# A change to a kernel

A Trainium2 kernel in raw Bass. Each change is traced through the code before it is run; then its result is given, and at the end why.

## The inputs

From the reference program:

~~~python
D_MODEL = 1024
BATCH = 1
SEQ = 512
DEPTH = 1
RET_HEADS = 4
RET_QK_DIM = 128
RET_V_DIM = 256
RET_CHUNK = 128
RET_QK_WIDTH = RET_HEADS * RET_QK_DIM
RET_V_WIDTH = RET_HEADS * RET_V_DIM
ROPE_BASE = 10000.0
SGU_GROUPS = 4
SGU_GROUP_DIM = 256
SGU_CHUNK = 128
SGU_WIDTH = SGU_GROUPS * SGU_GROUP_DIM
IN_WIDTHS = (RET_QK_WIDTH, RET_QK_WIDTH, RET_V_WIDTH, RET_V_WIDTH, SGU_WIDTH, SGU_WIDTH, D_MODEL, D_MODEL)
IN_WIDTH = 7168
IN_SPLITS = (512, 1024, 2048, 3072, 4096, 5120, 6144)
PEER_HEADS = 8
PEER_N_KEYS = 128
PEER_N_EXPERTS = PEER_N_KEYS * PEER_N_KEYS
PEER_KEY_DIM = 256
PEER_HALF = PEER_KEY_DIM // 2
PEER_TOPK = 16
PEER_TOKEN_BLOCK = 128
N_MOD = 6
EPS = 1e-6
_first_inputs = first_inputs
_narrow_inputs = first_inputs
CHUNK = 64
GDN_HEADS = 4
GDN_DK = 128
GDN_DV = 128
CONV_W = 4
GLA_HEADS = 4
GLA_DK = 64
GLA_DV = 128
GLA_RANK = 16
GLA_NORMALIZER = 16.0
HGRN_HEADS = 4
HGRN_EXPAND = 128
HGRN_DV = 128
LB_FLOOR = 1e-30
N_EXPERTS = 16
N_GROUPS = 4
def setup_inputs(seed=0):
    out = dict(first_inputs(seed))
    for name, value in second_inputs(seed + 1).items():
        if name != "x":
            out[name + "_2"] = value
    for name, value in third_inputs(seed + 2).items():
        if name != "x":
            out[name + "_3"] = value
    return out
def setup_inputs(seed=0):
    import zlib
    import numpy as np
    out = dict(_drawn_inputs(seed))
    spreads = {}
    factors = {}
    for name, (base, spread) in spreads.items():
        noise = np.random.default_rng([zlib.crc32(name.encode()), seed]).standard_normal(out[name].shape)
        drawn = base * np.exp(spread * noise) if base else spread * noise
        out[name] = __import__('jax').numpy.asarray(drawn.astype(out[name].dtype))
    for name, factor in factors.items():
        out[name] = (out[name] * factor).astype(out[name].dtype)
    return out
~~~

## The kernel

This version passes the check below. Parts that the changes do not touch are left out, as marked.

~~~python
from collections import namedtuple
from contextlib import ExitStack, contextmanager
from itertools import count
import numpy as np
import concourse.bass as bass
from concourse import mybir
F32 = mybir.dt.float32
U32 = mybir.dt.uint32
F32R = mybir.dt.float32r
ACT = mybir.ActivationFunctionType
ALU = mybir.AluOpType
AX = mybir.AxisListType
# ... lines 13 to 53 left out
    cut = w[:, lo:lo + width].rearrange("(k p) n -> p k n", p=P)
# ... lines 55 to 124 left out
def advance(steps, number):
    for _ in range(number):
        next(steps, None)
def project(nc, core, name, xT, runs, kt=KD, loads=(), beside=None, aside=None, after=None, deferred=False, begun=False):
# ... lines 129 to 136 left out
    with stage(nc, name, "free0", "free1", "convolved", "loaded", "first_run", "var_ready", "root_ready", *aside_signals, *after_signals) as (
# ... lines 138 to 154 left out
        def _(pe):
            if aside_pe is not None:
                aside_pe(pe, lambda t: bank(1 - base % 2, t), *aside_sems)
            for (_, number, layout, _), first in zip(runs, firsts):
                for _, turn, odd, c in pairs(pe, first, number):
# ... lines 160 to 162 left out
                    for half in range(2):
# ... lines 164 to 168 left out
                        for t in range(count):
                            for k in range(k2):
# ... lines 171 to 175 left out
                                elif layout == "feature":
# ... lines 177 to 188 left out
        def _(dve):
# ... lines 190 to 198 left out
            if aside_pe is not None:
                steps = aside_dve(lambda t: bank(1 - base % 2, t))(dve, *aside_sems)
                advance(steps, 1)
                dve.drain().then_inc(free[1 - base % 2], 1)
            for n, ((_, number, _, how), first) in enumerate(zip(runs, firsts)):
# ... lines 204 to 206 left out
                for j, _, odd, c in pairs(dve, first, number):
# ... lines 208 to 213 left out
                    if lines_first and not under_way:
                        advance(steps, 2)
                    if under_way and start > 2 * c + 2:
                        pass
                    elif not deferred or c + 1 < core.taken:
                        split_piece(nc, core, dve, c + 1, 0)
                    advance(steps, 2 if not lines_first else 0)
# ... lines 221 to 227 left out
                    advance(steps, 0 if lines_first and under_way else 2)
# ... lines 229 to 232 left out
                    for t in range(NT):
# ... lines 234 to 237 left out
                        elif how[0] == "mul":
# ... lines 239 to 249 left out
        def _(act):
            convs = 0
            steps = aside_act(act, *aside_sems) if aside_act is not None else iter(())
            for (_, number, layout, how), first in zip(runs, firsts):
# ... lines 254 to 256 left out
                for j, _, odd, c in pairs(act, first, number):
# ... lines 258 to 282 left out
                    if isinstance(c, int):
                        advance(steps, 1)
# ... lines 285 to 294 left out
class Pace:
    def __init__(self, part, eng, sems):
        self.steps, self.done = part(eng, *sems) if part is not None else iter(()), 0
    def until(self, number):
        advance(self.steps, number - self.done)
# ... lines 300 to 326 left out
def project_along(nc, core, name, xT, runs, banks, side, kt=KD):
# ... lines 328 to 334 left out
    with stage(nc, name, "freed", *[f"stashed{n}" for n in range(NT if stashing else 0)], "evacuated", "cast", "loaded", *side.signals) as (block, freed, *sems):
# ... lines 336 to 342 left out
        def _(pe):
            pace = Pace(side.pe, pe, sems)
            for i, (c, _, (_, _, layout, _)) in enumerate(chunks):
                for g, (t, half) in enumerate(paired):
# ... lines 347 to 364 left out
                    elif t == NT - 1:
# ... lines 366 to 545 left out
def closing(nc, core, name, src, yT, how, x, h, eps, rms, gain, shift, loads=(), rows=()):
# ... lines 547 to 554 left out
    with stage(nc, name, "loaded", "rows_loaded", "turned", "raised", "lowered", "summed", "var_ready", "root_ready", "cast", "normed", "transposed", "copied") as (
# ... lines 556 to 564 left out
        def _(pe):
# ... lines 566 to 573 left out
            def group(t, j, half):
# ... lines 575 to 584 left out
                elif t == NT - 1:
# ... lines 586 to 1139 left out
            copy(act, t, turned, copied)
            yield
    def pool_part(pool, loaded, masked, mixer_loaded, var_ready, root_ready, normed, mixed, gated, turned, copied, cleared):
        pool.dma_start(mixer[:], d["sgu_w_t"]).then_inc(mixer_loaded, 16)
        pool.wait_ge(mixer_loaded, 16)
        nc.gpsimd.affine_select(out=mixer[:], in_=mixer[:], compare_op=ALU.is_ge, fill=0.0, base=0,
                                pattern=[[0, SGU_GROUPS], [1, P]], channel_multiplier=-1).then_inc(masked, 1)
        inverse_root(nc, core, pool, mv[:, :, 1:2], 1e-6, var_ready, root_ready)
        yield
    def dve_part(dve, loaded, masked, mixer_loaded, var_ready, root_ready, normed, mixed, gated, turned, copied, cleared):
        def gate(t):
            dve.wait_ge(mixed, t + 1)
            for g in range(SGU_GROUPS):
                at = slice(g * SGU_DIM, (g + 1) * SGU_DIM)
                done = nc.vector.scalar_tensor_tensor(u[:, t, at], mixed_at(t, g), mixer_b[:, g:g + 1], u[:, t, at], ALU.add, ALU.mult)
            done.then_inc(gated, 1)
        row_stats(nc, core, dve, sv, mv, D, NT)
        dve.drain().then_inc(var_ready, 1)
        yield
        dve.wait_ge(root_ready, 2)
        dve.wait_ge(loaded, 16 * len(loads))
        for t in range(NT):
            nc.vector.tensor_scalar(sv(t), sv(t), mv[:, t, 0:1], mv[:, t, 1:2], ALU.subtract, ALU.mult)
            dve.drain()
            nc.vector.tensor_tensor(sv(t), sv(t), core.row_a[:], ALU.mult)
            dve.drain()
            nc.vector.tensor_tensor(sv(t), sv(t), core.row_b[:], ALU.add).then_inc(normed, 1)
            yield
            if t:
                gate(t - 1)
                yield
        gate(NT - 1)
        yield
        for t in range(NT):
            rest(dve, t, copied, cleared)
            yield
    return Side(("masked", "mixer_loaded", "var_ready", "root_ready", "normed", "mixed", "gated", "turned", "copied", "cleared"), SPATIAL_ORDER,
                pe_part, act_part, dve_part, pool_part, loads)
def first_mixer(nc, core, d, mod, c_col):
    with buffers(nc, a=[P, NT, D], b=[P, NT, D], c=[P, NT, D]) as (a, b, c):
        features = lambda buf: buf[:].rearrange("p t (q n) -> p (t q) n", n=SEQ)
        token_major = d["x"].rearrange("b (t p) f -> p (b t) f", p=P)
        yT = over(nc, core.h, "yT_high", [P, KD, SEQ], F32R), over(nc, b, "yT_low", [P, KD, SEQ], F32R)
        project(nc, core, "in_qkv", core.hT, [("qk", 1, "token", ("act", ACT.Copy, columns(a))),
                                              ("qk", 1, "token", ("act", ACT.Copy, lambda t, j: columns(a)(t, 1))),
                                              ("v", 2, "token", ("act", ACT.Copy, columns(b)))], aside=other_rows(nc, core, d, mod, c_col), begun=True)
        with buffers(nc, cosine=[P, NT, 64], sine=[P, NT, 64]) as (cosine, sine):
            project_along(nc, core, "retain", core.hT, [("g_ret", 2, "token", ("act", ACT.Silu, columns(core.x)))], (6, 7),
                          retention(nc, core, d, mod, a, b, core.h, features(c), a, cosine, sine))
        project_along(nc, core, "in_gate_a", core.hT, [("gate_a", 2, "token", ("act", ACT.Sigmoid, columns(c)))], (0, 1, 2, 3),
                      retention_features(nc, core, d, mod, a, core.x, yT))
        project(nc, core, "ret_out", yT, [("ret_out", 2, "token", ("mul", columns(c), columns(a)))])
        project(nc, core, "in_usv", core.hT, [("u", 2, "token", ("act", ACT.Gelu, columns(c))),
                                              ("sv", 2, "token", ("act", ACT.Gelu, columns(b)))])
        with buffers(nc, mixer=[P, SGU_GROUPS, P], mixer_b=[P, SGU_GROUPS]) as (mixer, mixer_b):
            project_along(nc, core, "in_gate_b", core.hT, [("gate_b", 2, "token", ("act", ACT.Sigmoid, columns(core.x)))], (0, 1, 2, 3),
                          spatial(nc, core, d, c, b, yT, mixer, mixer_b))
        project(nc, core, "sgu_out", yT, [("sgu_out", 2, "token", ("mad", columns(core.x), columns(a)))])
        closing(nc, core, "out1", a, (over(nc, c, "mergedT_high", [P, KD, SEQ], F32R), yT[1]), ("mad", lambda j: mod[:, 2, j * BANK:(j + 1) * BANK]),
                core.x, core.h, 1e-6, True, mod[:, 4, :], mod[:, 3, :], loads=[(core.x[:], token_major)])
PEER_HEADS, PEER_KEYS, TOPK = 8, 128, 16
PICKS = PEER_HEADS * TOPK
PAIRS = 2 * PEER_HEADS
LOWEST = -3.0e38
def top8_first(nc, dve, n, values, spare, top, index):
    for g in range(n):
        nc.vector.max(top[:, g, 0:8], values(g))
    dve.drain()
    for g in range(n):
        nc.vector.max_index(index[:, g, 0:8], top[:, g, 0:8], values(g))
        nc.vector.match_replace(spare(g), top[:, g, 0:8], values(g), LOWEST)
    dve.drain()
def top8_second(nc, dve, n, spare, top, index):
    for g in range(n):
        nc.vector.max(top[:, g, 8:16], spare(g))
    dve.drain()
    for g in range(n):
        nc.vector.max_index(index[:, g, 8:16], top[:, g, 8:16], spare(g))
    dve.drain()
UNITS = 4
# ... lines 1220 to 1229 stand in the diff
ROOT_PICKS = (24, 40)
def square_sum(nc, scratch, x, out):
    return nc.vector.tensor_tensor_reduce(out=scratch, in0=x, in1=x, scale=1.0, scalar=0.0, op0=ALU.mult, op1=ALU.add, accum_out=out)
def root_of_squares(nc, core, pool, v, squared, done, number):
    pool.wait_ge(squared, number + 1)
    nc.gpsimd.tensor_scalar(v, v, 1.0 / D, 1e-6, ALU.mult, ALU.add).then_inc(done, 1)
    pool.wait_ge(done, 4 * number + 1)
    nc.gpsimd.tensor_tensor(v, v, core.minus_half[:, 0, :], ALU.pow).then_inc(done, 1)
def root_of_variance(nc, core, pool, v, done, number):
    nc.gpsimd.tensor_scalar(v, v, 1e-5, None, ALU.add).then_inc(done, 1)
    pool.wait_ge(done, 2 * number + 1)
    nc.gpsimd.tensor_tensor(v, v, core.minus_half[:, 0, :], ALU.pow).then_inc(done, 1)
def leave(nc, core, first_g, gain, shift):
    t, h = NT - 1, core.h
    mv = core.mv[:, t, :]
    x_rows, h_rows = [buf[:, t, :].rearrange("p (a b) -> p a b", a=KD) for buf in (core.x, h)]
    plan_splits(core, 2 * core.taken + 1)
    with stage(nc, "leave", "squared", "var_ready", "root_ready", "normed", "transposed", "copied", "cast", "lowered") as (
            block, squared, var_ready, root_ready, normed, transposed, copied, cast, lowered):
        @block.sync
        def _(sp):
            load_ahead(core, sp, core.splits + 2)
        @block.gpsimd
        def _(pool):
            root_of_squares(nc, core, pool, mv[:, 1:2], squared, root_ready, 0)
            pool.wait_ge(var_ready, 1)
            root_of_variance(nc, core, pool, mv[:, 1:2], root_ready, 1)
        @block.tensor
        def _(pe):
            def warm(bank):
                for _ in range(WARMING):
                    nc.tensor.matmul(core.ps[:, bank, :], core.ones[:], core.x[:, 0, 0:BANK], start=True, stop=True)
            for n in range(t):
                transpose_tile(nc, core, n, KD, h, transposed)
            warm(2 * t)
            pe.wait_ge(normed, 1)
            transpose_tile(nc, core, t, KD, h, transposed)
            pe.wait_ge(lowered, 1)
            warm(0)
        @block.scalar
        def _(act):
            for n in range(2 * NT):
                if n == 2 * t:
                    cast_piece(nc, core, act, core.taken, 0).then_inc(cast, 1)
                act.wait_ge(transposed, n + 1)
                nc.scalar.copy(core.hT[0][transposed_bank(KD, n)], transposed_view(core, n)).then_inc(copied, 1)
        @block.vector
        def _(dve):
            def lower(n):
                at = transposed_bank(KD, n)
                dve.wait_ge(copied, n + 1)
                return nc.vector.tensor_tensor(core.hT[1][at], transposed_view(core, n), core.hT[0][at].bitcast(F32), ALU.subtract)
            square_sum(nc, h[:, t, :], core.x[:, t, :], mv[:, 1:2]).then_inc(squared, 1)
            lower(0).then_inc(lowered, 1)
            dve.wait_ge(root_ready, 2)
            nc.vector.scalar_tensor_tensor(x_rows, x_rows, mv[:, 1:2], first_g, ALU.mult, ALU.mult)
            dve.drain()
            row_stats(nc, core, dve, lambda g: core.x[:, t, :], core.mv[:, t:t + 1, :], D, 1, 2 * t)
            dve.drain().then_inc(var_ready, 1)
            nc.vector.scalar_tensor_tensor(h_rows, x_rows, mv[:, 0:1], gain, ALU.subtract, ALU.mult)
            dve.wait_ge(root_ready, 4)
            dve.drain()
            nc.vector.scalar_tensor_tensor(h_rows, h_rows, mv[:, 1:2], shift, ALU.mult, ALU.add).then_inc(normed, 1)
            for n in range(1, 2 * t):
                lower(n)
            low_piece(nc, core, dve, core.taken, 0, cast, 1)
            lower(2 * t)
            lower(2 * t + 1)
def peer(nc, core, d, mod):
    H, K, Q = UNIT_HEADS, TOPK, UNIT_PICKS
    rows = d["peer_uv"]
    gate2, product_tmp = mod[:, 5, :], mod[:, 4, :]
    first = take(core, "peer_q", UNITS)
    start = plan_splits(core, 2 * core.taken)
    total_picks = NT * PICKS
    slot_of = list(EARLY_ORDER)
    slot_of += range(4, SLOTS_UV)
    while len(slot_of) < total_picks:
        slot_of.append(slot_of[len(slot_of) - SLOTS_UV])
    turn_of = [slot_of[:n].count(slot_of[n]) for n in range(total_picks)]
    last_of = [max([m for m in range(n) if slot_of[m] == slot_of[n]], default=None) for n in range(total_picks)]
    with buffers(nc, qT=[P, PAIRS, SEQ], keysT=[P, PAIRS, PEER_KEYS], scores_even=[P, PAIRS, PEER_KEYS],
                 expert=([P, NT, PICKS], U32), sub_s=[P, UNIT_PAIRS, K], sub_i=([P, UNIT_PAIRS, K], U32), sub_f=[P, UNIT_PAIRS, K],
                 top_i=([P, H, K], U32), digit=([P, Q], U32), digit_f=[P, Q], key_f=[P, 2, Q], steps=[P, K],
                 total=[P, H], gates=[P, 2, PEER_HEADS, K], score=[P, PICKS], weight=[P, PICKS]) as (
            qT, keysT, scores_even, expert, sub_s, sub_i, sub_f, top_i, digit, digit_f, key_f, steps, total, gates, score, weight):
        with stage(nc, "peer", "keys_loaded", "queried", "kept", "turned", "cast", "steps_ready", "evacuated", "projected", "key_scored", "copied", "read", "shifted",
                      "raised", "routed", "dotted", "activated", "taken_early", "weighted", "used_slot", "summed", "added", "rows_loaded", "squared", "var_ready", "root_ready",
                      *[f"arrived{b}" for b in range(SLOTS_UV)]) as (
                    block, keys_loaded, queried, kept, turned, cast, steps_ready, evacuated, projected, key_scored, copied, read, shifted, raised, routed,
                    dotted, activated, taken_early, weighted, used_slot, summed, added, rows_loaded, squared, var_ready, root_ready, *arrived):
            in_mod = over(nc, mod, "slots_mod", [P, 2, 2 * D])
            in_rows = over(nc, core.row_a, "slots_rows", [P, 1, 2 * D])
            in_ring = over(nc, core.high, "slots_ring", [P, 4, 2 * D])
            in_features = over(nc, core.hT_whole, "slots_features", [P, 4, 2 * D])
            scores_odd = over(nc, core.hT_whole, "scores_odd", [P, PAIRS, PEER_KEYS])
            in_raw = over(nc, core.raw, "slots_raw", [P, 2, 2 * D])
            slots = [in_mod[:, 0], in_mod[:, 1], in_rows[:, 0], in_raw[:, 0], in_raw[:, 1], in_ring[:, 0], in_ring[:, 2], in_features[:, 2],
                     in_ring[:, 1], in_ring[:, 3], in_features[:, 1], in_features[:, 3]]
            room = core.tmp[:].rearrange("p a n -> p (a n)")
            spare_keys = room[:, 0:512].rearrange("p (g n) -> p g n", g=UNIT_PAIRS)
            sums = room[:, 512:1024].rearrange("p (h n) -> p h n", h=H)
            spare_sums = room[:, 1024:1536].rearrange("p (h n) -> p h n", h=H)
            diagonal = room[:, 1536:2048].rearrange("p (b n) -> p b n", b=DIAGONALS)
            cand = sums.rearrange("p h (i j) -> p h i j", i=K)
            key_scores = lambda t: (scores_even, scores_odd)[t % 2]
            first_g, gain, shift = qT[:, 0:KD, 0:P], qT[:, KD:2 * KD, 0:P], qT[:, 0:KD, P:2 * P]
            query = room[:, 1536:2048]
            banks = lambda t: [core.ps[:, 4 + 2 * (t % 2) + q, :] for q in range(2)]
            @block.sync
            def _(sp):
                sp.dma_start(keysT[:], d["sub_keys_t"]).then_inc(keys_loaded, 16)
                load_ahead(core, sp, core.splits)
                sp.wait_ge(key_scored, 2 * UNITS)
                for buf, vec in ((first_g, d["final_g"]), (gain, d["ln0_g_2"]), (shift, d["ln0_b_2"])):
                    sp.dma_start(buf, vec.partition_broadcast(P).rearrange("p (a b) -> p a b", a=KD)).then_inc(rows_loaded, 16)
            @block.gpsimd
            def _(pool):
                nc.gpsimd.iota(steps[:], pattern=[[1, K]], base=0, channel_multiplier=0,
                               allow_small_or_imprecise_dtypes=True).then_inc(steps_ready, 1)
                for n in range(total_picks):
# ... lines 1351 to 1363 stand in the diff
                    elif last_of[n] is not None:
                        pool.wait_ge(used_slot, last_of[n] - EARLY + 1)
                    nc.gpsimd.indirect_dma_start(
                        out=slots[slot_of[n]], out_offset=None, in_=rows,
                        in_offset=bass.IndirectOffsetOnAxis(ap=expert[:, t, i:i + 1], axis=0),
                    ).then_inc(arrived[slot_of[n]], 16)
                    if t and i == ROOT_PICKS[0]:
                        root_of_squares(nc, core, pool, core.mv[:, t - 1, 1:2], squared, root_ready, t - 1)
                    elif t and i == ROOT_PICKS[1]:
                        pool.wait_ge(var_ready, t)
                        root_of_variance(nc, core, pool, core.mv[:, t - 1, 1:2], root_ready, 2 * t - 1)
            @block.tensor
            def _(pe):
                def score_unit(t, j, bank):
                    for g in range(UNIT_PAIRS):
                        mm = nc.tensor.matmul(core.ps[:, bank, g * P:(g + 1) * P], qT[:, UNIT_PAIRS * j + g, t * P:(t + 1) * P],
                                              keysT[:, UNIT_PAIRS * j + g, :], start=True, stop=True)
                    mm.then_inc(key_scored, 1)
                def query_first(half):
                    pe.wait_ge(core.split[half], first + 1)
                    w = weights(core, half, P, KD // 2, BANK)
                    for k in range(KD // 2):
                        kk = half * KD // 2 + k
                        mm = product(nc, core.ps[:, 4, :], halves(core.hT, kk, slice(0, P)), [v[:, k, :] for v in w], kk == 0, kk == KD - 1)
                    return mm
                def query_rest(f, half, ks):
                    w = weights(core, half, P, KD // 2, BANK)
                    for k in ks:
                        kk = half * KD // 2 + k
                        mm = product(nc, core.ps[:, f, 0:SEQ - P], [v[:, k, f * P:(f + 1) * P] for v in w],
                                     halves(core.hT, kk, slice(P, SEQ)), kk == 0, kk == KD - 1)
                    return mm
                query_first(0)
                query_first(1).then_inc(queried, 1)
                query_rest(0, 0, range(0, 2))
                pe.wait_ge(kept, 1)
                for f in range(4):
                    mm = nc.tensor.transpose(core.ps[:, 5, f * P:(f + 1) * P], query[:, f * P:(f + 1) * P], core.ident[:])
                mm.then_inc(turned, 1)
                query_rest(0, 0, range(2, KD // 2))
                pe.wait_ge(keys_loaded, 16)
                pe.wait_ge(kept, 2)
                score_unit(0, 0, 6)
                for f in range(1, 4):
                    mm = query_rest(f, 0, range(KD // 2))
                mm.then_inc(core.used, 1)
                for f in range(4):
                    query_rest(f, 1, range(KD // 2)).then_inc(core.products, 1)
                for j in range(1, UNITS):
                    c = first + j
                    for half in range(2):
                        pe.wait_ge(core.split[half], c + 1)
                        w = weights(core, half, P, KD // 2, BANK)
                        for f in range(4):
                            if half == 0:
                                pe.wait_ge(evacuated, 4 * (j - 1) + f + 1)
                            for k in range(KD // 2):
                                kk = half * KD // 2 + k
                                mm = product(nc, core.ps[:, f, :], [v[:, k, f * P:(f + 1) * P] for v in w],
                                             halves(core.hT, kk, slice(None)), kk == 0, kk == KD - 1)
                            if half == 1:
                                mm.then_inc(core.products, 1)
                            if half == 0 and f == 3:
                                mm.then_inc(core.used, 1)
                            if half == 0 and f == 0 and j >= 2:
                                if j == 3:
                                    pe.wait_ge(copied, 1)
                                pe.wait_ge(evacuated, 4 * j)
                                score_unit(0, j - 1, 6 + (j - 1) % 2)
                pe.drain().then_inc(projected, 1)
                pe.wait_ge(evacuated, 4 * UNITS)
                pe.wait_ge(copied, 2)
                score_unit(0, UNITS - 1, 7)
                for t in range(NT):
                    if t + 1 < NT:
                        if t:
                            pe.wait_ge(copied, UNITS * (t + 1))
                        for j in range(UNITS):
                            score_unit(t + 1, j, j)
                    if t == 1:
                        pe.wait_ge(copied, UNITS)
                    if t >= 2:
                        pe.wait_ge(added, t - 1)
                    for i in range(0 if t else EARLY, PICKS):
                        n = t * PICKS + i
                        pe.wait_ge(weighted, n - EARLY + 1)
                        for q in range(2):
                            mm = nc.tensor.matmul(banks(t)[q], diagonal[:, n % DIAGONALS, :],
                                                  slots[slot_of[n]][:, D + q * BANK:D + (q + 1) * BANK], start=i == (0 if t else EARLY), stop=i == PICKS - 1)
# ... lines 1453 to 1455 left out
            def _(dve):
# ... lines 1457 to 1474 left out
                def route(m):
                    t, j = divmod(m, UNITS)
# ... lines 1477 to 1526 left out
                    nc.vector.tensor_reduce(total[:], top, AX.X, ALU.add)
                    dve.drain()
                    nc.vector.reciprocal(total[:], total[:])
                    dve.drain()
                    nc.vector.tensor_tensor(top, top, total[:].unsqueeze(2).to_broadcast([P, H, K]), ALU.mult)
                    yield
                    dve.drain()
                def weigh(n):
                    t, i = divmod(n, PICKS)
                    dve.wait_ge(activated, n + 1)
                    if n >= EARLY + DIAGONALS:
                        dve.wait_ge(used_slot, n - EARLY - DIAGONALS + 1)
                    gate = gates[:, t % 2].rearrange("p h k -> p (h k)")[:, i:i + 1]
                    nc.vector.tensor_scalar(diagonal[:, n % DIAGONALS, :], core.ident[:], weight[:, i:i + 1], gate,
                                            ALU.mult, ALU.mult).then_inc(weighted, 1)
                def dot(n):
                    t, i = divmod(n, PICKS)
                    dve.wait_ge(arrived[slot_of[n]], 16 * (turn_of[n] + 1))
                    u = slots[slot_of[n]][:, 0:D]
                    nc.vector.tensor_tensor_reduce(out=u, in0=u, in1=core.h[:, t, :], scale=1.0, scalar=0.0, op0=ALU.mult, op1=ALU.add,
                                                   accum_out=score[:, i:i + 1]).then_inc(dotted, 1)
                def sum_early(lo, hi):
                    dve.wait_ge(activated, hi)
                    own = slice(lo, hi)
                    nc.vector.tensor_tensor(weight[:, own], weight[:, own], gates[:, 0].rearrange("p h k -> p (h k)")[:, own], ALU.mult)
                    dve.drain()
                    for n in range(lo, hi):
                        v = slots[slot_of[n]][:, D:2 * D]
                        if n == 0:
                            done = nc.vector.tensor_scalar(product_tmp, v, weight[:, n:n + 1], None, ALU.mult)
                        else:
                            done = nc.vector.scalar_tensor_tensor(product_tmp, v, weight[:, n:n + 1], product_tmp, ALU.mult, ALU.add)
                        done.then_inc(taken_early, 1)
                        dve.drain()
                def add_experts(t):
                    dve.wait_ge(summed, t + 1)
                    if t == 0:
                        for q in range(2):
                            part = product_tmp[:, q * BANK:(q + 1) * BANK]
                            nc.vector.tensor_tensor(part, banks(t)[q], part, ALU.add)
                        dve.drain()
                        nc.vector.tensor_tensor(product_tmp, product_tmp, gate2, ALU.mult)
                    else:
                        for q in range(2):
                            nc.vector.tensor_tensor(product_tmp[:, q * BANK:(q + 1) * BANK], banks(t)[q], gate2[:, q * BANK:(q + 1) * BANK], ALU.mult)
                    dve.drain().then_inc(added, 1)
                    nc.vector.tensor_tensor(core.x[:, t, :], core.x[:, t, :], product_tmp, ALU.add)
                def norm_step(t, step):
                    x, h, mv = core.x[:, t, :], core.h[:, t, :], core.mv[:, t, :]
                    x_rows, h_rows = x.rearrange("p (a b) -> p a b", a=KD), h.rearrange("p (a b) -> p a b", a=KD)
                    parts = core.bn[:, 2 * t:2 * t + 2, :]
                    dve.drain()
                    if step == 0:
                        square_sum(nc, h, x, mv[:, 1:2]).then_inc(squared, 1)
                    elif step == 1:
                        dve.wait_ge(rows_loaded, 48)
                        dve.wait_ge(root_ready, 4 * t + 2)
                        nc.vector.scalar_tensor_tensor(x_rows, x_rows, mv[:, 1:2], first_g, ALU.mult, ALU.mult)
                    elif step < 4:
                        nc.vector.bn_stats(parts[:, step - 2, :], x[:, (step - 2) * BANK:(step - 1) * BANK])
                    elif step == 4:
                        nc.vector.bn_aggr(mv, parts.rearrange("p q s -> p (q s)"))
                        dve.drain().then_inc(var_ready, 1)
                    elif step == 5:
                        nc.vector.scalar_tensor_tensor(h_rows, x_rows, mv[:, 0:1], gain, ALU.subtract, ALU.mult)
                    else:
                        dve.wait_ge(root_ready, 4 * t + 4)
                        nc.vector.scalar_tensor_tensor(h_rows, h_rows, mv[:, 1:2], shift, ALU.mult, ALU.add)
                split_first(nc, core, dve, start, first)
                dve.wait_ge(steps_ready, 1)
                def early(batch):
                    for n in range(*EARLY_BATCHES[batch]):
                        dot(n)
                router = route(0)
                advance(router, 10)
                low_piece(nc, core, dve, first + 1, 0, cast, 1)
                advance(router, 7)
                low_piece(nc, core, dve, first + 1, 1, cast, 2)
                advance(router, Q)
                low_piece(nc, core, dve, first + 2, 0, cast, 3)
# ... lines 1607 to 1623 stand in the diff
                    if n % Q == 0 or n == EARLY:
                        router = route(m) if m < NT * UNITS else iter(())
# ... lines 1626 to 1632 stand in the diff
                        norm_step(t - 1, NORM_PICKS.index(i))
                weigh(total_picks - 1)
                add_experts(NT - 1)
            @block.scalar
            def _(act):
                def copy_scores(m, bank):
                    t, j = divmod(m, UNITS)
                    if t >= 2:
                        act.wait_ge(read, m - 2 * UNITS + 1)
                    act.wait_ge(key_scored, m + 1)
                    nc.scalar.copy(key_scores(t)[:, UNIT_PAIRS * j:UNIT_PAIRS * (j + 1), :],
                                   core.ps[:, bank, :].rearrange("p (g n) -> p g n", g=UNIT_PAIRS)).then_inc(copied, 1)
                def raise_scores(m):
                    t, j = divmod(m, UNITS)
                    top = gates[:, t % 2, H * j:H * (j + 1), :]
                    act.wait_ge(shifted, m + 1)
                    nc.scalar.activation(top, top, ACT.Exp).then_inc(raised, 1)
                def activate(n):
                    i = n % PICKS
                    act.wait_ge(dotted, n + 1)
                    nc.scalar.activation(weight[:, i:i + 1], score[:, i:i + 1], ACT.Gelu).then_inc(activated, 1)
                act.wait_ge(queried, 1)
                nc.scalar.copy(query, core.ps[:, 4, :]).then_inc(kept, 1)
                act.wait_ge(turned, 1)
                nc.scalar.copy(qT[:, 0:4, 0:P], core.ps[:, 5, :].rearrange("p (f t) -> p f t", f=4)).then_inc(kept, 1)
                copy_scores(0, 6)
                cast_piece(nc, core, act, first + 1, 0).then_inc(cast, 1)
# ... lines 1660 to 1665 stand in the diff
                        nc.scalar.copy(qT[:, 4 * j + f, lo:SEQ], core.ps[:, f, 0:SEQ - lo]).then_inc(evacuated, 1)
# ... lines 1667 to 1679 stand in the diff
                    if j == 0:
                        raise_scores(0)
                    if j < UNITS - 2:
                        cast_piece(nc, core, act, first + j + 2, 0).then_inc(cast, 1)
                copy_scores(UNITS - 1, 7)
                for j in range(UNITS):
                    copy_scores(UNITS + j, j)
                for n in range(EARLY, total_picks):
                    t, i = divmod(n, PICKS)
                    activate(n)
                    if n % Q == Q // 2 + 4 and n // Q + LEAD < NT * UNITS:
                        raise_scores(n // Q + LEAD)
                    if i == 2 and 1 <= t < NT - 1:
                        for j in range(UNITS):
                            copy_scores(UNITS * (t + 1) + j, j)
        leave(nc, core, first_g, gain, shift)
def block_one(nc, core, d):
    with buffers(nc, mod=[P, 6, D], c_col=[P, KD]) as (mod, c_col):
        first_rows(nc, core, d, mod, c_col)
        first_mixer(nc, core, d, mod, c_col)
        peer(nc, core, d, mod)
def plan_one(d):
    w_in = d["w_in"][0]
    plan = []
    add = lambda name, w, lo, n: plan.extend((name, kmajor(w, lo + i * BANK, BANK)) for i in range(n))
    add("qk", w_in, 0, 2)
    add("v", w_in, 1024, 2)
    add("g_ret", w_in, 2048, 2)
    add("gate_a", w_in, 5120, 2)
    add("ret_out", d["w_ret_out"][0], 0, 2)
    add("u", w_in, 3072, 2)
    add("sv", w_in, 4096, 2)
    add("gate_b", w_in, 6144, 2)
    add("sgu_out", d["w_sgu_out"][0], 0, 2)
    add("out1", d["w_out"][0], 0, 2)
    add("peer_q", d["peer_w_q"][0], 0, 4)
    return plan
STRIP = [0, 512, 896, 1152]
PACKED = 1280
def strip(buf, s, lo=0, hi=None):
    return buf[:, STRIP[s] + lo:STRIP[s] + (SEQ - s * P if hi is None else hi)]
def soft_maximum(nc, name, parts):
    with stage(nc, name, "shifted", "logged") as (block, shifted, logged):
        @block.vector
        def _(dve):
            for x, _, sign, bias, _, _ in parts:
                nc.vector.tensor_scalar(x, x, sign, bias, ALU.mult, ALU.add).then_inc(shifted, 1)
            for n, (x, tmp, _, _, a, _) in enumerate(parts):
                dve.wait_ge(logged, n + 1)
                nc.vector.scalar_tensor_tensor(x, x, a, tmp, ALU.max, ALU.add)
        @block.scalar
        def _(act):
            for n, (x, tmp, _, _, _, minus_a) in enumerate(parts):
                act.wait_ge(shifted, n + 1)
                nc.scalar.activation(tmp, x, ACT.Abs, bias=minus_a)
            act.drain()
            for x, tmp, *_ in parts:
                nc.scalar.activation(tmp, tmp, ACT.Exp, scale=-1.0)
            act.drain()
            for x, tmp, *_ in parts:
                nc.scalar.activation(tmp, tmp, ACT.Ln, bias=1.0).then_inc(logged, 1)
def load_rows(nc, name, loads, zeroed=()):
    with stage(nc, name, "loaded") as (block, loaded):
        @block.sync
        def _(sp):
            for dst, src in loads:
                sp.dma_start(dst, src).then_inc(loaded, 16)
            sp.wait_ge(loaded, 16 * len(loads))
        if zeroed:
            @block.gpsimd
            def _(pool):
                for z in zeroed:
                    nc.gpsimd.memset(z, 0.0)
def row_columns(nc, core, name, rows, cols, h):
    with stage(nc, name, "turned") as (block, turned):
        @block.tensor
        def _(pe):
            for n, row in enumerate(rows):
                for t in range(NT):
                    mm = nc.tensor.transpose(core.ps[:, n, t * h:(t + 1) * h], row[:, t * P:(t + 1) * P], core.ident[0:h, 0:h])
# ... lines 1760 to 1766 left out
def gated_heads(nc, core, y, gate, gain, width, before=None):
# ... lines 1768 to 2531 left out
def branch_features(nc, core, o, gate, gain, share, oT, squash_share, tables, loads, ahead, bound=None):
# ... lines 2533 to 2574 left out
    def dve_part(dve, loaded, squashed, var_ready, root_ready, normed, turned, copied, come, *more):
# ... lines 2576 to 2583 left out
        advance(bounding, 1)
        for t in range(NT):
# ... lines 2586 to 2590 left out
            if t in (1, 3):
                advance(bounding, 1)
# ... lines 2593 to 2601 left out
def second_mixer(nc, core, d):
    with buffers(nc, o=[P, NT, SEQ], gain=[P, P], lr=[16, SEQ]) as (o, gain, lr):
# ... lines 2604 to 2613 left out
        early = lambda name: (name, 1, "token", ("act", ACT.Copy, columns(core.h)))
        share = lambda name: (name, 1, "token", ("act", ACT.Sigmoid, lambda t, j: columns(core.h)(t, 1)))
        delta_branch(nc, core, d, lr, o)
        with buffers(nc, masks=[P, LEVELS, P], qkT=[P, 4, SEQ], v=[P, NT, SEQ], w2=[16, 256], b2=[P, 2], logs=[P, 2, SEQ], last=[P, 2, NT]) as (
# ... lines 2618 to 2621 left out
            gla_branch(nc, core, o, masks, qkT, v, last, [early("mb")])
        with buffers(nc, masks=[P, LEVELS, P], q=[P, 4, SEQ], logs=[P, 4, SEQ], v=[P, NT, SEQ], k=[P, 4, SEQ], last=[P, 4, NT], lb=[P, 7, 4]) as (
# ... lines 2624 to 2628 left out
            hgrn_branch(nc, core, o, masks, q, k, logs, v, last, [early("mc")])
# ... lines 2630 to 2634 left out
def place_experts(nc, core, d, combine, picked, base, slot_steps, piece_steps, rows_of, row_room, row_steps, token_codes):
    n, lists = NT * EXPERTS, NT * GROUPS
    first = take(core, "router", 1)
# ... lines 2638 to 3158 left out
def plan_two(d):
# ... lines 3160 to 3168 left out
    plan += [("router", kmajor(d["w_router_2"], 0, EXPERTS))]
# ... lines 3170 to 3792 left out
~~~

## The check

Each version is built for the chip and then run in the instruction-level simulator with its race detector on. The run must end, and the outputs must be finite and agree with the reference within bounds. A version can fail by a data race, a semaphore race, a deadlock, NaN or inf, wrong values, a read of memory that it has not written, or a refusal by the build. The simulator fills memory that was never written with NaN and refuses most reads of bytes that still belong to an earlier tile.

## Change 1, to the kernel above

~~~diff
--- before.py
+++ after.py
@@ -1220,10 +1220,10 @@
 UNIT_HEADS = PEER_HEADS // UNITS
 UNIT_PAIRS = 2 * UNIT_HEADS
 UNIT_PICKS = PICKS // UNITS
-EARLY = 10
-EARLY_BATCHES = ((0, 3), (3, 6), (6, 10))
+EARLY = 13
+EARLY_BATCHES = ((0, 3), (3, 6), (6, 9), (9, 13))
 SLOTS_UV = 12
-EARLY_ORDER = (0, 1, 2, 0, 1, 2, 3, 0, 1, 2, 4, 5, 6, 7, 8, 9, 10, 11, 0, 1, 2, 3)
+EARLY_ORDER = (0, 1, 2, 0, 1, 2, 0, 1, 2, 3, 0, 1, 2, 4, 5, 6, 7, 8, 9, 10, 11, 0, 1, 2, 3)
 DIAGONALS = 4
 LEAD = 2
 NORM_PICKS = (8, 24, 26, 28, 30, 34, 46)
@@ -1351,13 +1351,13 @@
                     t, i = divmod(n, PICKS)
                     if n % Q == 0:
                         pool.wait_ge(routed, n // Q + 1)
-                    if n == 6:
+                    if n == 9:
                         pool.wait_ge(core.split[0], first + UNITS)
-                    elif n == 10:
+                    elif n == 13:
                         pool.wait_ge(core.split[1], first + UNITS)
-                    elif n == 11:
+                    elif n == 14:
                         pool.wait_ge(core.used, first + UNITS)
-                    elif n == 14:
+                    elif n == 17:
                         pool.wait_ge(projected, 1)
                     elif last_of[n] is not None and last_of[n] < EARLY:
                         pool.wait_ge(taken_early, last_of[n] + 1)
@@ -1607,17 +1607,18 @@
                 early(0)
                 sum_early(*EARLY_BATCHES[0])
                 low_piece(nc, core, dve, first + 2, 1, cast, 4)
+                early(1)
+                sum_early(*EARLY_BATCHES[1])
                 router = route(1)
-                advance(router, 10)
                 low_piece(nc, core, dve, first + 3, 0, cast, 5)
-                early(1)
-                advance(router, 3)
-                sum_early(*EARLY_BATCHES[1])
+                advance(router, 5)
+                early(2)
                 low_piece(nc, core, dve, first + 3, 1, cast, 6)
-                advance(router, 7)
-                early(2)
+                sum_early(*EARLY_BATCHES[2])
+                advance(router, 15)
+                early(3)
                 advance(router, Q)
-                sum_early(*EARLY_BATCHES[2])
+                sum_early(*EARLY_BATCHES[3])
                 for n in range(EARLY, total_picks):
                     t, i = divmod(n, PICKS)
                     m = n // Q + LEAD
@@ -1626,7 +1627,7 @@
                     dot(n)
                     if n > EARLY:
                         weigh(n - 1)
-                    advance(router, 2 if n < EARLY + 6 else 1)
+                    advance(router, 2 if n < EARLY + 9 else 1)
                     if t and i == 4:
                         add_experts(t - 1)
                     elif t and i in NORM_PICKS:
@@ -1660,6 +1661,9 @@
                 for j in range(UNITS):
                     if j >= 2:
                         copy_scores(j - 1, 6 + (j - 1) % 2)
+                    if j == UNITS - 1:
+                        for n in range(*EARLY_BATCHES[2]):
+                            activate(n)
                     for f in range(4):
                         act.wait_ge(core.products, QUARTERS * (first + j) + f + 1)
                         lo = 0 if j else P
@@ -1667,13 +1671,13 @@
                         if (j, f) == (1, 3):
                             for n in range(*EARLY_BATCHES[0]):
                                 activate(n)
-                        if (j, f) == (2, 3):
+                        if (j, f) == (2, 1):
                             for n in range(*EARLY_BATCHES[1]):
                                 activate(n)
-                        if (j, f) == (3, 0):
+                        if (j, f) == (3, 1):
                             raise_scores(1)
-                        if (j, f) == (3, 1):
-                            for n in range(*EARLY_BATCHES[2]):
+                        if (j, f) == (3, 2):
+                            for n in range(*EARLY_BATCHES[3]):
                                 activate(n)
                     if j < UNITS - 1:
                         cast_piece(nc, core, act, first + j + 1, 1).then_inc(cast, 1)
~~~

### Trace

1. Hunks in order.
 - Constants: `EARLY` goes from 10 to 13, the batches from three to four, and `EARLY_ORDER` from 22 to 25 entries. These feed `slot_of`, `turn_of`, `last_of`, `taken_early`, `used_slot`, `weighted` and the PE's range.
 - Pool: the gates for `split[0]`, `split[1]`, `used` and `projected` move from n = 6, 10, 11, 14 to n = 9, 13, 14, 17.
 - DVE prologue: dots, early sums, low pieces and router steps are reordered.
 - DVE loop: double router steps run until `EARLY + 9`.
 - ACT: activates 6..8 come before j = 3's copies, activates 3..5 at (2,1), `raise_scores(1)` at (3,1), and activates 9..12 at (3,2).

2. Slot table.
 - n = 0..12 take slots 0,1,2,0,1,2,0,1,2,3,0,1,2.
 - n = 13..20 take 4..11, and n = 21..24 take 0,1,2,3.
 - `range(4, SLOTS_UV)` then gives n = 25..32 slots 4..11, and n = 33 copies n = 21, slot 0.
 - Any 12 consecutive picks from 13 on are distinct. The length disagrees with nothing: 25 + 8 = 33.

3. Do the one-off gates still protect each first use?
 - Slot 3 (`in_raw[:, 0]`) first appears at n = 9, gated by `core.split[0]`. Slot 4 (`in_raw[:, 1]`) appears at n = 13, gated by `core.split[1]`.
 - Slots 5, 6, 7 (ring 0, ring 2, features 2) are n = 14, 15, 16, behind `core.used`.
 - Slots 8..11 are n = 17..20, behind `projected`.
 - The old gates stood before the same slots: 6→3, 10→4, 11→5, 14→8. Each new gate sits on a pick with `last_of` None, so the elif chain swallows no reuse wait. The routed wait is a separate `if`. Closed.

4. Reuse of slots.
 - n = 3,4,5 wait for `taken_early` 1,2,3, n = 6,7,8 for 4,5,6, and n = 10,11,12 for 7,8,9.
 - n = 21,22,23 wait for 11,12,13, since their last picks are 10,11,12. n = 24 has last pick 9 and waits for 10.
 - n = 25 has last pick 13 and waits for `used_slot >= 1`. The PE's first early-free pick is 13, with `weighted >= 1`. The increment of `used_slot` is in left-out lines, but its base is shifted through the same name `EARLY`.
 - `taken_early` rises on the read of v, which follows the wait on `activated`, hence the dot's in-place write of u. The overwriting DMA is ordered after both.
 - `turn_of` for slot 0 at n = 0,3,6,10,21 is 0..4, so `arrived` waits are 16, 32, 48, 64, 80. Each reissue follows a DVE instruction behind the previous full count. The Trainium skill's "DMA: Bandwidth & Descriptors" page warns that two transfers in flight on one semaphore may mix their counts; here only one is in flight per slot.

5. Does one batch need a slot that its own sum frees? Batches use slots (0,1,2), (0,1,2), (0,1,2), (3,0,1,2), distinct inside each. `early(3)` needs `taken_early` up to 9, and `sum_early(6, 9)` stands before it. No cycle there.

6. Could DVE and ACT deadlock before j = 2 ends?
 - ACT at (1,3) activates 0..2 from `early(0)`. DVE then sums 0..2, does `low_piece(first + 2, 1, cast, 4)`, dots 3..5, and waits for `activated >= 6`.
 - ACT reaches (2,1) after `copy_scores(1, 7)` and the products of j = 2, f = 1. The PE needs `split[0]` and `split[1]` at first + 3. Both low pieces of first + 2 precede DVE's wait.
 - The score copy needs `key_scored` 2, issued in j = 2 half 0 after `evacuated` 8, which j = 1 has supplied.
 - `cast_piece(first + 3, 0)` is issued by ACT at the end of j = 1. Its own waits are left out; if it waits for the PE to finish half 0 of j = 2, that half needs `split[0]` first + 3 and `evacuated` up to 8, both already supplied. Closes.

7. j = 3.
 - `copy_scores(2, 6)` needs `key_scored` 3. The PE issues it after j = 3, half 0, f = 0, which needs `split[0]` first + 4, from `low_piece(first + 3, 0, cast, 5)`. DVE runs that after `sum_early(3, 6)`, which step 6 freed.
 - ACT then needs `dotted` 7..9. DVE gets to `early(2)` after five steps of `route(1)`. Those can need copied scores of unit 1, copied at the start of j = 2.
 - DVE's `low_piece(first + 3, 1, cast, 6)` waits for the cast at the end of ACT's j = 2, which precedes the new activates. Then `sum_early(6, 9)` waits for `activated >= 9`, which ACT gives before its f = 0 copy.
 - ACT's f = 0 and f = 1 copies need half 1 products, so `split[1]` first + 4, already supplied. No cycle.

8. Could `raise_scores(1)` at (3,1), before activates 9..12, meet a DVE wait for either?
 - DVE issues 5 + 15 = 20 steps, then `early(3)`, then Q steps, then waits for `activated >= 13`. The body of `route` is left out, so the steps that raise `shifted` and wait `raised` are bounded from the old schedule.
 - Old unit 2: ACT calls `raise_scores(2)` after activate(20). DVE's weigh(21) at n = 22 would block, so `shifted` comes within the steps of n = 10..21: 6*2 + 6 = 18.
 - In an ordinary unit, 20 steps precede the dot of pick 20, so the wait on `raised` is no earlier than step 21.
 - For `route(1)`, `shifted` therefore comes within the 20 steps. A `raised` wait lies after `early(3)`, when ACT has everything for (3,1). Even a `raised` wait inside the 20 would be met, since ACT at (3,1) needs only PE products. Then `dotted` 13 is available for (3,2). Closed.

9. Router length.
 - `route(1)` had 10 + 3 + 7 + 32 = 52 steps; now 5 + 15 + 32 = 52.
 - `route(2)` had 12 + 16 = 28 over n = 10..31. Now n = 13..21 give 18 and n = 22..31 give 10, again 28.
 - Is `shifted` still early enough? Through n = 21 the total is 18, as before. Before dot(20) only 7*2 = 14 steps have run, so a `raised` wait at step 21 or later comes after that dot. No hang, and unit 2 is not dropped half-finished at n = 32.

10. Data columns.
 - `sum_early` multiplies weight[:, lo:hi] by unit 0's gates, with picks 0..12 < 32; `route(1)` works on heads 2 and 3, columns 32..63 of gates. `score` columns are distinct per pick.
 - All 13 early products go into `product_tmp`, first written at n = 0. Each is followed by `dve.drain()`, which matters because the Trainium skill's VectorE page says the automatic flush does not make a same-engine read safe.
 - PE starts at i = 13 with `start=i == (0 if t else EARLY)` and covers 13..127, so no pick is lost or counted twice. Banks 4 and 5 get their start flag at 13.

11. Diagonals: `weigh(13..16)` use four tiles without a wait, and weigh(17) waits for `used_slot >= 1`, the use of pick 13. `n % 4` agrees on both sides. ACT writes `weight` for t = 1 only after dot(128 + i), which DVE issues after the early sums and after weigh has completed long before. Fine.

12. Weighing: gates, counts and router totals all shift consistently. The riskiest new access is the third load of slots 0..2 at n = 6..8 and the fourth at 10..12, closed by `pool.wait_ge(taken_early, last_of[n] + 1)`. The riskiest order is ACT's activates 6..8 ahead of j = 3's copies, closed by DVE doing `low_piece(first + 3, 0, ...)` and `early(2)` without needing those copies. The unseen route body leaves a small doubt. The forecast is a pass.

Verdict before the run: it passes the check (chance of passing: 90 in 100).

### Result

The version passed the check.

## Why change 1 passed

A near version deadlocked:

~~~text
DeadlockException: Deadlock detected!
simulate(): machine quiescent with 52 timeline(s) still parked — deadlock:
  core 0 I-12106: parked on SemWait { wait: SyncWait { sync_type: semaphore, id: 119, ant_name: Some("peer_shifted"), wait_mode: sem_ge_imm, wait_value: Some(3), wait_reg: None }, receive_overhead_ns: 8 }
  core 0 I-13155: parked on SemWait { wait: SyncWait { sync_type: semaphore, id: 97, ant_name: Some("barrier_Pool_Activation_PE_DVE_SP_release"), wait_mode: sem_ge_imm, wait_value: Some(1), wait_reg: None }, receive_overhead_ns: 0 }
[cut]
~~~

From that version to this one:

~~~diff
--- before.py
+++ after.py
@@ -1628,5 +1628,5 @@
                     if n > EARLY:
                         weigh(n - 1)
-                    advance(router, 2 if n < EARLY + 6 else 1)
+                    advance(router, 2 if n < EARLY + 9 else 1)
                     if t and i == 4:
                         add_experts(t - 1)
~~~

The tightest place is the router's pace at the start of the DVE loop. ACT runs `activate(20)`, then `raise_scores(2)`, whose `act.wait_ge(shifted, m + 1)` waits for 3. `activate(21)` comes after it. DVE at n = 22 runs `dot(22)`, then `weigh(21)`, which waits for `activated` 22. So `route(2)` must raise `shifted` in the steps taken through n = 21.

The kernel before the change took 6*2 + 6 = 18 steps over n = 10..21 and passed, so 18 suffice. With `EARLY = 13` the loop starts three picks later. `advance(router, 2 if n < EARLY + 9 else 1)` gives 9*2 = 18 over n = 13..21, and again 28 through n = 31.

The near version kept `EARLY + 6`: 6*2 + 3 = 15 steps. Its message has a wait parked on `peer_shifted` at value 3, which matches m = 2. The engine is not named; it is likely ACT, with DVE likely held at `weigh(21)`. The two runs place the raise of `shifted` in steps 16 to 18, though the body of `route` is left out. The rule comes from the code: a step that raises a semaphore must be issued before its own engine waits on work behind that semaphore. The slot reloads whose last pick is below `EARLY` hold through `pool.wait_ge(taken_early, last_of[n] + 1)`.

On a chip. No chip run of this version is shown, and a pass in the simulator leaves that open.

The trace in hindsight. The forecast was right. Steps 8 and 9 decided it: `weigh(21)` at n = 22 as the blocking point, and 18 router steps through n = 21 before and after the change. That is the margin the near version lost, with 15. One aside in step 8 is too wide: a `raised` wait in the first five steps of `route(1)` would not be met, since ACT reaches (3,1) only after activates 6..8, which need `early(2)`; the step's own bound of step 21 or later rules that case out, so the conclusion stands. Step 12 named the reloads and the activates 6..8 as riskiest, while the near run shows the step count to be a place that really breaks. Steps 8 and 9 bounded the left-out body of `route` from the passing schedule; steps 4 and 6 also touched left-out lines, the increment of `used_slot` and the waits of `cast_piece`. The pass settles in the simulator the doubt over `shifted` and `raised` for `route(1)` and `route(2)`.

To carry over. When a change moves the first pick of a loop that advances a generator step by step, recount the steps issued before the first wait that depends on the generator's signal, and compare that count, and the unit's total, with the passing schedule.
